# A change to a kernel

A Trainium2 kernel in Tile. Each change is traced through the code before it is run; then its result is given, and at the end why.

## The inputs

From the reference program:

~~~python
D_MODEL = 1024
BATCH = 1
SEQ = 256
DEPTH = 2
GRID_W = 64
CTX_LEN = 256
MLA_HEADS = 8
QK_NOPE = 64
QK_ROPE = 32
V_HEAD = 64
Q_LORA = 384
KV_LORA = 256
AXIS_ROPE = QK_ROPE // 2
ROPE_BASE = 10000.0
Q_BLOCK = 128
FNET_GROUPS = 4
FNET_GROUP_W = 64
FNET_W = FNET_GROUPS * FNET_GROUP_W
HYENA_W = 256
HYENA_CONV = 3
FILTER_EMB = 33
FILTER_ORDER = 64
DECAY_TARGET = 1e-2
FAST_DECAY_PCT = 0.3
SLOW_DECAY_PCT = 1.5
MLA_W = MLA_HEADS * V_HEAD
MIX_W = MLA_W + FNET_W + HYENA_W
OFF_Q = 0
OFF_KV = OFF_Q + Q_LORA
OFF_KR = OFF_KV + KV_LORA
OFF_F = OFF_KR + QK_ROPE
OFF_H = OFF_F + FNET_W
IN_W = OFF_H + 3 * HYENA_W
D_FF = 4 * D_MODEL
N_MOD = 6
EPS = 1e-6
N_MIXERS = 3
D_FF_2 = 4 * D_MODEL
NORM_EPS = 1e-6
DN_K_HEADS = 8
DN_V_HEADS = 16
DN_HEAD_K = 128
DN_HEAD_V = 128
DN_GROUP = DN_V_HEADS // DN_K_HEADS
DN_K_DIM = DN_K_HEADS * DN_HEAD_K
DN_V_DIM = DN_V_HEADS * DN_HEAD_V
DN_QKV_DIM = 2 * DN_K_DIM + DN_V_DIM
DN_IN_DIM = DN_QKV_DIM + DN_V_DIM + 4 * DN_V_HEADS
def setup_inputs(seed=0):
    out = dict(first_inputs(seed))
    for name, value in second_inputs(seed + 1).items():
        if name != "x":
            out[name + "_2"] = value
    return out
def setup_inputs(seed=0):
    import zlib
    import numpy as np
    out = dict(_drawn_inputs(seed))
    spreads = {}
    factors = {'ctx': 3.406,
     'norm1_g': 3.678,
     'q_norm_g': 8.0,
     'kv_norm_g': 8.0,
     'hy_conv_b': 8.0,
     'hy_b1': 8.0,
     'hy_freq': 8.0,
     'hy_b2': 8.0,
     'norm_mix_g_2': 5.967,
     'norm_ffn_g_2': 4.451,
     'dn_norm_g_2': 8.0,
     'gla_gate_b2_2': 5.646,
     'gla_norm_g_2': 8.0}
    for name, (base, spread) in spreads.items():
        noise = np.random.default_rng([zlib.crc32(name.encode()), seed]).standard_normal(out[name].shape)
        drawn = base * np.exp(spread * noise) if base else spread * noise
        out[name] = jnp.asarray(drawn.astype(out[name].dtype))
    for name, factor in factors.items():
        out[name] = (out[name] * factor).astype(out[name].dtype)
    return out
~~~

## The kernel

This version passes the check below. Parts that the changes do not touch are left out, as marked.

~~~python
import math
from contextlib import ExitStack
import numpy as np
import concourse.bass as bass
import concourse.tile as tile
from concourse import mybir
F32 = mybir.dt.float32
F32R = mybir.dt.float32r
BF16 = mybir.dt.bfloat16
AF = mybir.ActivationFunctionType
ALU = mybir.AluOpType
AX = mybir.AxisListType.X
PSUM = bass.MemoryType.PSUM
DRAM = bass.MemoryType.DRAM
P = 128
L = 256
EPS = 1e-6
NEG = -1e30
def _c(a):
    return np.ascontiguousarray(a)
def _tiles(w):
    k, m = w.shape
    return _c(w.reshape(k // P, P, m // P, P).transpose(2, 1, 0, 3))
def _moving(w):
    return _c(w.reshape(4, 2, P, 12, 512).transpose(3, 0, 2, 1, 4))
def _slabs(w):
    return _c(w.reshape(8, 4, P, 4, 256).transpose(0, 3, 2, 1, 4))
def _fm(v):
    return _c(v.reshape(-1, P).T)
def _tok(x):
    return _c(x.reshape(L, 8, P).transpose(2, 1, 0))
_SW = np.concatenate([np.arange(8, 16), np.arange(0, 8), np.arange(24, 32), np.arange(16, 24)])
def _constants():
# ... lines 34 to 47 left out
        same = (i[:, None] // (2 * s)) == (i[None, :] // (2 * s))
# ... lines 49 to 51 left out
    gm[0, :, 7] = gm[1, :, 7] = np.eye(P)
    c["k_gm"] = _c(gm.transpose(1, 0, 2, 3))
    sel = np.zeros((P, 2))
    for g in range(4):
        sel[32 * g, 0] = sel[32 * g + 1, 1] = 1
    c["k_sel"] = sel
    dup = np.zeros((64, P))
    for k in range(64):
        dup[k, k % 32 :: 32] = 1
    c["k_dup"] = dup
    a64 = 2 * np.pi * np.outer(np.arange(64), np.arange(64)) / 64
    cs = np.zeros((P, 2, P))
    for g in range(2):
        s = slice(64 * g, 64 * g + 64)
        cs[s, 0, s] = np.cos(a64) / 128
        cs[s, 1, s] = np.sin(a64) / 128
# ... lines 68 to 93 left out
    col = np.tile(np.arange(64, dtype=f32), 4)
# ... lines 95 to 102 left out
    one = np.ones((64, 2 * L))
    c["k_rq"] = np.stack([np.concatenate([one, co, si], 0), np.concatenate([co, si, one], 0)], 1)
    return {k: _c(v.astype(np.float32)) for k, v in c.items()}
def host_arrays(i):
# ... lines 107 to 154 left out
    a["dwin"] = _tiles(np.concatenate(cols, 1))
# ... lines 156 to 160 left out
    a["dad"] = _c(np.stack([i["dn_a_log_2"][0].reshape(32), i["dn_dt_bias_2"][0].reshape(32)], 1))
    a["dng"] = _c(i["dn_norm_g_2"][0].reshape(P, 1))
    w = i["dn_w_out_2"][0]
    a["dwout"] = _c(w.reshape(4, 4, P, 4, 256).transpose(0, 3, 2, 1, 4))
# ... lines 165 to 177 left out
class Net:
    def __init__(self, ctx, tc, a, out, dbg):
        self.tc, self.nc, self.a, self.out, self.dbg = tc, tc.nc, a, out, dbg
        pool = lambda n, b, **k: ctx.enter_context(tc.tile_pool(name=n, bufs=b, **k))
        self.cp = pool("cst", 1)
        self.wp = pool("wts", 3)
        self.ap = pool("act", 1)
        self.sp = pool("sml", 2)
        self.ps = pool("psum", 1, space=PSUM)
        self.dp = pool("scr", 2, space=DRAM)
        self.n = 0
    def dump(self, name, ap):
        if self.dbg and name in self.dbg:
            self.nc.sync.dma_start(self.dbg[name], ap)
    def mm_ps(self):
        return self.ps.tile([P, 512], F32, tag="mm", bufs=3, name="mm")
    def a_ps(self):
        return self.ps.tile([P, 512], F32, tag="a", bufs=4, name="aps")
    def g(self, n=512):
        return self.gp.tile([P, 512], F32, tag="g", bufs=self.ng, name="g")[:, :n]
    def r(self, n=512):
        return self.rp.tile([P, 512], F32R, tag="r", bufs=self.nr, name="r")[:, :n]
    def pair(self, src, n=512):
        if n <= 256:
            t = self.r()
            hi, lo = t[:, :n], t[:, 256 : 256 + n]
        else:
            hi, lo = self.r(), self.r()
        self.split(hi[:, :n], lo[:, :n], src)
        return hi, lo
    def const(self, name, pool=None, dt=F32):
        src = self.a[name]
        t = (pool or self.cp).tile(list(src.shape), dt, name=name, tag=name, bufs=1)
        self.nc.sync.dma_start(t, src)
        return t
    def split(self, hi, lo, src):
        self.nc.scalar.copy(hi, src)
        self.nc.vector.tensor_tensor(lo, src, hi.bitcast(F32), ALU.subtract)
    def weight(self, src):
        shp = list(src.shape)
        raw = self.wp.tile(shp, F32, tag="wr", bufs=3, name="wr")
        self.nc.sync.dma_start(raw, src)
        hi = self.wp.tile(shp, F32R, tag="wh", bufs=3, name="wh")
        lo = self.wp.tile(shp, F32R, tag="wl", bufs=3, name="wl")
        self.split(hi, lo, raw)
        return hi, lo
    def mm3(self, ps, w, rhs, n0, n1):
        wh, wl = w
        mm = self.nc.tensor.matmul
        last = len(rhs) - 1
        for k, (rh, rl) in enumerate(rhs):
            mm(ps, wh[:, k, :], rh[:, n0:n1], start=k == 0, stop=False)
            mm(ps, wh[:, k, :], rl[:, n0:n1], start=False, stop=False)
            mm(ps, wl[:, k, :], rh[:, n0:n1], start=False, stop=k == last)
    def lin(self, src, rhs, n0, n1):
        w = self.weight(src)
        ps = self.mm_ps()
        self.mm3(ps[:, : n1 - n0], w, rhs, n0, n1)
        return ps[:, : n1 - n0]
    def silu_c(self, name):
        nc = self.nc
        raw = self.cp.tile([P, 8, 2], F32, name=name, tag=name)
        nc.sync.dma_start(raw, self.a[name])
        t = self.cp.tile([P, 8, 32], F32, name=name + "s", tag=name + "s")
        nc.gpsimd.memset(t, 0.0)
        nc.scalar.activation(t[:, :, 0:2], raw, AF.Silu)
        return t
    def modulation(self, wname, bname, cs, tag):
        nc = self.nc
        bias = self.cp.tile([P, 48], F32, name=bname, tag=bname)
        nc.sync.dma_start(bias, self.a[bname])
        mod = self.cp.tile([P, 48, 2], F32, name="mod" + tag, tag="mod" + tag)
        def chunk(cc):
            ps = self.ps.tile([P, 512], F32, tag="md", bufs=1, name="md")
            for q in range(4):
                raw = self.wp.tile([P, 2, 512], F32, tag="wm", bufs=3, name="wm")
                nc.sync.dma_start(raw, self.a[wname][cc, q])
                for k in range(2):
                    c = 2 * (q % 2) + k
                    nc.tensor.matmul(ps[32 * c : 32 * c + 32], cs[:, 2 * q + k, :], raw[:, k, :],
                                     start=q < 2, stop=q > 1, tile_position=(0, 32 * c))
            ev = self.g()
            nc.scalar.copy(ev, ps)
            po = self.a_ps()
            for j in range(4):
                nc.tensor.matmul(po[:, 2 * j : 2 * j + 2], ev[:, 128 * j : 128 * j + 128], self.sel, start=True, stop=True)
            nc.vector.tensor_tensor(mod[:, 4 * cc : 4 * cc + 4, :], po[:, :8].rearrange("p (a b) -> p a b", b=2),
                                    bias[:, 4 * cc : 4 * cc + 4].unsqueeze(2).to_broadcast([P, 4, 2]), ALU.add)
        return mod, chunk
    def gscale(self, mod, ch, gname, tag):
        nc = self.nc
        g = self.cp.tile([P, 8], F32, name=gname, tag=gname)
        nc.sync.dma_start(g, self.a[gname])
        t = self.cp.tile([P, 8, 2], F32, name="gs" + tag, tag="gs" + tag)
        nc.vector.tensor_scalar(t, mod[:, 8 * ch : 8 * ch + 8, :], 1.0, None, ALU.add)
        nc.vector.tensor_tensor(t, t, g.unsqueeze(2).to_broadcast([P, 8, 2]), ALU.mult)
        return t
    def rsqrt(self, a, shp, tag):
        nc = self.nc
        r = self.sp.tile(shp, F32, tag="rsr" + tag, name="rsr")
        y = self.sp.tile(shp, F32, tag="rsy" + tag, name="rsy")
        t = self.sp.tile(shp, F32, tag="rst" + tag, name="rst")
        nc.vector.reciprocal(r, a)
        nc.scalar.activation(y, r, AF.Sqrt)
        nc.vector.tensor_tensor(t, y, y, ALU.mult)
        nc.vector.tensor_tensor(t, t, a, ALU.mult)
        nc.vector.tensor_scalar(t, t, -0.5, 1.5, ALU.mult, ALU.add)
        nc.vector.tensor_tensor(y, y, t, ALU.mult)
        return y, r
    def token_mean(self, sq, nb, d, tag):
        nc = self.nc
        ps = self.a_ps()
        for b in range(nb):
            nc.tensor.matmul(ps[:, b : b + 1], sq[:, P * b : P * b + P], self.ones[:, 0:1], start=True, stop=True)
        a = self.sp.tile([P, nb], F32, tag="tm" + tag, name="tm")
        nc.vector.tensor_scalar(a, ps[:, :nb], 1.0 / d, EPS, ALU.mult, ALU.add)
        return a
    def bcast(self, y, nb):
        ps = self.a_ps()
        for b in range(nb):
            self.nc.tensor.matmul(ps[:, P * b : P * b + P], y[:, b : b + 1].to_broadcast([P, P]), self.ident, start=True, stop=True)
        return ps[:, : P * nb]
    def stream_rstd(self, xs, n0, n1):
        nc = self.nc
        n = n1 - n0
        acc = self.g(n)
        nc.scalar.activation(acc, xs[:, 0, n0:n1], AF.Square)
        for k in range(1, 8):
            t = self.g(n)
            nc.scalar.activation(t, xs[:, k, n0:n1], AF.Square)
            nc.vector.tensor_tensor(acc, acc, t, ALU.add)
        a = self.token_mean(acc, n // P, 1024.0, "n")
        y, _ = self.rsqrt(a, [P, n // P], f"n{n}")
        return self.bcast(y, n // P)
    def norm_mod(self, xs, streams, gs, mod, shch, tag="h"):
        nc = self.nc
        n0, n1 = streams[0][0], streams[-1][1]
        rs = self.stream_rstd(xs, n0, n1)
        out = []
        for k in range(8):
            t = self.g(n1 - n0)
            nc.vector.tensor_tensor(t, xs[:, k, n0:n1], rs, ALU.mult)
            hi, lo = self.r(), self.r()
            for (c0, c1, v) in streams:
                sl = t[:, c0 - n0 : c1 - n0]
                nc.vector.tensor_scalar(sl, sl, gs[:, k, v : v + 1], mod[:, 8 * shch + k, v : v + 1], ALU.mult, ALU.add)
            self.split(hi[:, n0:n1], lo[:, n0:n1], t)
            out.append((hi, lo))
        return out
    def residual(self, xs, m, ps, mod, gch, streams, n0):
        for (c0, c1, v) in streams:
            self.nc.vector.scalar_tensor_tensor(xs[:, m, c0:c1], ps[:, c0 - n0 : c1 - n0], mod[:, 8 * gch + m, v : v + 1],
                                                xs[:, m, c0:c1], ALU.mult, ALU.add)
    def mlp(self, xs, h, w1, w2, mod, gch, streams):
        nc = self.nc
        n0, n1 = streams[0][0], streams[-1][1]
        n = n1 - n0
        for s in range(8):
            hid = []
            for m in range(4):
                ps = self.lin(self.a[w1][4 * s + m], h, n0, n1)
                t = self.g(n)
                nc.scalar.activation(t, ps, AF.Relu)
                nc.vector.tensor_tensor(t, t, ps, ALU.mult)
                hid.append(self.pair(t, n))
            for mp in range(4):
                wh, wl = self.weight(self.a[w2][s, mp])
                for m in range(2):
                    c = slice(P * m, P * m + P)
                    ps = self.mm_ps()[:, :n]
                    self.mm3(ps, (wh[:, :, c], wl[:, :, c]), hid, 0, n)
                    self.residual(xs, 2 * mp + m, ps, mod, gch, streams, n0)
            self.background(1)
    def pools(self, st, ng, nr):
        self.n += 1
        self.ng, self.nr = ng, nr
        self.gp = st.enter_context(self.tc.tile_pool(name=f"gen{self.n}", bufs=1))
        self.rp = st.enter_context(self.tc.tile_pool(name=f"rnd{self.n}", bufs=1))
    def background(self, n):
        for _ in range(n):
            if self.bg:
                self.bg.pop(0)()
    def sin_rr(self, dst, ps, b, f, shp):
        nc = self.nc
        t = self.g()[: shp[0], : shp[1]]
        r = self.g()[: shp[0], : shp[1]]
        nc.vector.tensor_scalar(t, ps, b, f, ALU.add, ALU.mult)
        nc.vector.tensor_scalar(r, t, 1.0 / (2 * math.pi), 12582912.0, ALU.mult, ALU.add)
        nc.vector.tensor_scalar(r, r, -12582912.0, None, ALU.add)
        for cst in (6.28125, 0.0019350051879882812, 3.019916050561733e-07):
            nc.vector.scalar_tensor_tensor(t, r, -cst, t, ALU.mult, ALU.add)
        nc.vector.tensor_scalar(t, t, 3.1415925, -3.1415925, ALU.min, ALU.max)
        nc.scalar.activation(dst, t, AF.Sin)
    def hyena_filter(self, l):
        nc, a = self.nc, self.a
        sp = self.sp
        def ld(n):
            t = sp.tile(list(a[n].shape), F32, tag="hf" + n[:-2], bufs=1, name=n)
            nc.sync.dma_start(t, a[n])
            return t
        w1, w2, hv = ld(f"hw1_{l}"), ld(f"hw2_{l}"), ld(f"hv_{l}")
# ... lines 379 to 387 left out
        ps = self.a_ps()
# ... lines 389 to 391 left out
        ps = self.a_ps()
# ... lines 393 to 395 left out
        hd = [self.g(), self.g()]
# ... lines 397 to 410 left out
        kf = self.fp.tile([P, 3, 2, 256], F32, name="kf", tag="kf")
# ... lines 412 to 431 left out
    def first_layer(self, l, xs, mod, kf):
        nc, a, tc = self.nc, self.a, self.tc
        K = self.k
        ap, sp = self.ap, self.sp
        both = l == 0
        NS = 2 if both else 1
        N = 256 * NS
        st = [(0, 256, 0), (256, 512, 1)]
        ost = st[:NS]
        def small(n):
            t = self.cp.tile(list(a[n].shape), F32, name=n, tag=n)
            nc.sync.dma_start(t, a[n])
            return t
        hcw, hcb, hd = small(f"hcw_{l}"), small(f"hcb_{l}"), small(f"hd_{l}")
        qg, kvg = small(f"qg_{l}"), small(f"kvg_{l}")
        gs = self.gscale(mod, 1, f"g1_{l}", f"1_{l}")
        h = self.norm_mod(xs, st, gs, mod, 0)
        win = a[f"win_{l}"]
# ... lines 450 to 475 left out
        ps = self.lin(win[10], h, 0, 512)
        krt = sp.tile([64, 512], F32, tag="krt", bufs=1, name="krt")
# ... lines 478 to 480 left out
        ykv, _ = self.rsqrt(av, [P, 4], "n512")
# ... lines 482 to 497 left out
        yq, _ = self.rsqrt(aq, [P, N // P], f"n{N}")
        rq = sp.tile([P, N // P], F32, tag="rq", bufs=1, name="rq")
        nc.vector.tensor_scalar(rq, yq, 1.0 / math.sqrt(96.0), None, ALU.mult)
        cat = [None] * 8
        def put(i, ps):
            cat[i] = self.pair(ps, N)
        zt = [self.g(N), self.g(N)]
# ... lines 505 to 515 left out
        Y = [[self.g(N), self.g(N)] for _ in range(2)]
        for k in range(2):
# ... lines 518 to 522 left out
            A, B, D = (kf[:, j, k].unsqueeze(1).to_broadcast([P, NS, 256]) for j in range(3))
            v3 = lambda t: t.rearrange("p (s c) -> p s c", c=256)
            t0, t1 = self.g(N), self.g(N)
            y0, y1 = Y[0][k], Y[1][k]
# ... lines 527 to 545 left out
        pf = [[self.g(), self.g()] for _ in range(NS)]
        for s in range(NS):
            for t in range(2):
                pp = self.a_ps()
# ... lines 550 to 553 left out
        for c in range(2):
            po = self.a_ps()
            for s in range(NS):
                n = 0
                for t in range(2):
                    for j, cn in ((0, "k_cl"), (1, "k_sl")):
                        nc.tensor.matmul(po[:, 256 * s : 256 * s + 256], pf[s][t][:, 256 * c + P * j : 256 * c + P * j + P], K[cn][:, t],
                                         start=n == 0, stop=n == 3)
                        n += 1
            put(4 + c, po[:, :N])
        pk = self.a_ps()
        nc.tensor.matmul(pk, K["k_dup"], krt, start=True, stop=True)
        krd = self.g()
        nc.scalar.copy(krd, pk)
        wv = self.weight(a[f"wuv_{l}"])
        V = [self.g() for _ in range(4)]
# ... lines 570 to 579 left out
        for hh in range(8):
# ... lines 581 to 591 left out
            for s in range(NS):
                k0 = 0 if s == 0 else 256
                nk = (512 - k0) // P
                PT = [self.g().rearrange("p (k q) -> p k q", q=256) for _ in range(nk // 2)]
                for qb in range(2):
# ... lines 597 to 600 left out
                    st4 = sp.tile([P, 4], F32, tag="smx", bufs=3, name="smx")
# ... lines 602 to 619 left out
        for m in range(8):
            w = self.weight(a[f"wout_{l}"][m])
            ps = self.mm_ps()[:, :N]
            order = [6, 7, 4, 5, 0, 1, 2, 3]
# ... lines 624 to 628 left out
            self.residual(xs, m, ps, mod, 2, ost, 0)
        self.dump(f"mix{l}", xs)
        gs = self.gscale(mod, 4, f"g2_{l}", f"2_{l}")
        h = self.norm_mod(xs, ost, gs, mod, 3)
        self.mlp(xs, h, f"w1_{l}", f"w2_{l}", mod, 5, ost)
        self.dump(f"lay{l}", xs)
    def deltanet(self, xs, mod):
        nc, a, ap, sp = self.nc, self.a, self.dn, self.sp
        mm = nc.tensor.matmul
        st = [(0, 256, 0), (256, 512, 1)]
        gs = self.gscale(mod, 1, "ng_0", "3")
        h = self.norm_mod(xs, st, gs, mod, 0)
        C = lambda ch: slice(P * ch, P * ch + P)
        U = self.const("k_u", ap)
# ... lines 643 to 646 left out
        dmb = ap.tile([P, 2, P], BF16, name="dmb", tag="dmb")
        idb = ap.tile([P, P], BF16, name="idb", tag="idb")
# ... lines 649 to 653 left out
        for j in range(2):
            t = ap.tile([P, 2, 260], F32, name=f"dpad{j}", tag=f"dpad{j}")
# ... lines 656 to 658 left out
        XX = ap.tile([P, 2, 256], F32, name="XX", tag="XX")
        nc.gpsimd.memset(XX, 0.0)
        X = XX[:, 0].rearrange("p (r c) -> p r c", c=16)
        nc.gpsimd.memset(XX[:, 0, ::17], 1.0)
        ps = self.lin(a["dwin"][0], h, 0, 512)
        gb, t0, t1 = self.g()[:64], self.g()[:32], self.g()[:32]
        nea = sp.tile([32, 1], F32, tag="nea", bufs=1, name="nea")
# ... lines 666 to 670 left out
        nc.scalar.activation(t1, t1, AF.Ln, bias=1.0)
# ... lines 672 to 677 left out
        gt = ap.tile([P, 4, 64], F32, name="gt", tag="gt")
# ... lines 679 to 684 left out
        W4 = lambda n: ap.tile([P, 2, 4, 16], F32, name=n, tag=n)
# ... lines 686 to 695 left out
        KD = 8 * P
        Tf, TbT, TfT, Tb = 0, 1, 2, 3
        og = []
        for hd in range(8):
            win = a["dwin"]
            kq = ap.tile([P, 2, 512], F32, tag="kq", bufs=2, name="kq")
            vf = []
            for j in range(4):
# ... lines 704 to 715 left out
                else:
                    nc.scalar.activation(acc, acc, AF.Silu)
                    vf.append(acc)
            zs = []
            for j in range(2):
                ps = self.lin(win[5 + 6 * hd + j], h, 0, 512)
                z = self.g()
                nc.scalar.activation(z, ps, AF.Silu)
                zs.append(z)
# ... lines 725 to 730 left out
            a8 = sp.tile([P, 8], F32, tag="a8", name="a8")
            nc.vector.tensor_scalar(a8, pn[:, :8], EPS, None, ALU.add)
            y8, r8 = self.rsqrt(a8, [P, 8], "8")
            nk = sp.tile([P, 4], F32, tag="nk", name="nk")
            nc.vector.tensor_tensor(nk, a8[:, :4], y8[:, :4], ALU.mult)
            rqs = sp.tile([P, 4], F32, tag="rqs", name="rqs")
            nc.vector.tensor_scalar(rqs, y8[:, 4:], 128.0 ** -0.5, None, ALU.mult)
            mb = sp.tile([P, 2, 4, 2], F32, tag="mb", name="mb")
            mbt = sp.tile([P, 2, 4, 2], F32, tag="mbt", name="mbt")
# ... lines 740 to 757 left out
            D = []
            Mt = ap.tile([P, 4, 2, 2, P], F32, tag="Mt", name="Mt")
# ... lines 760 to 776 left out
            din = self.dp.tile([8, 16, 256], F32, tag="din", name="din")
            Mv = Mt.rearrange("p c d v i -> p (c d v) i")
            for b in range(8):
                B = slice(16 * b, 16 * b + 16)
                nc.sync.dma_start(din[b].rearrange("s (r c) -> r s c", c=16), Mv[B, :, B])
            dv = din.rearrange("b (c d v) x -> d (b c) v x", c=4, d=2)
            nl = self.g(256)
            N = self.g(256)
            nc.sync.dma_start(nl[0:64], dv[0])
            nc.sync.dma_start(N[64:128], dv[1])
            N3 = N.rearrange("p (r c) -> p r c", c=16)
            nc.scalar.copy(N3[0:64], nl[0:64].rearrange("p (r c) -> p c r", c=16))
            pr = self.g(256)
            for i in range(1, 16):
# ... lines 791 to 794 left out
            TT = ap.tile([P, 4, 8, P], F32, tag="TT", name="TT")
            nc.gpsimd.memset(TT, 0.0)
            dout = self.dp.tile([8, 32, 256], F32, tag="dout", name="dout")
# ... lines 798 to 802 left out
            for b in range(8):
                B = slice(16 * b, 16 * b + 16)
                nc.sync.dma_start(TTv[B, :, B], dout[b].rearrange("s (r c) -> r s c", c=16))
            nc.vector.tensor_tensor(Mt[:, :, 0], Mt[:, :, 0], Mt[:, :, 1], ALU.add)
            def mix(base, dk, p, np_, s):
                t0 = TT[:, base, p]
                return bass.AP(t0.tensor, t0.offset, [list(t0.ap[0]), [2 * s, np_ * P // (2 * s)], [s + dk * KD, 2], [1, s]])
            def cols(t, par, s):
                return t.rearrange("p (q two c) -> p q two c", two=2, c=s)[:, :, par]
            for lv in range(3):
                s = 16 << lv
                for hf in range(2):
# ... lines 815 to 820 left out
                    Y = self.g()
                    nc.scalar.copy(Y, py)
                    FT = self.g()
# ... lines 824 to 838 left out
            S = None
            ot = [self.g(), self.g()]
            seen = set()
            for step in range(4):
                Sn = self.g() if step < 3 else None
                for d in range(2):
# ... lines 845 to 847 left out
                    if step:
                        pks = self.a_ps()
                        mm(pks[:, :256], ks(0), S[:, 256 * d : 256 * d + 256], start=True, stop=True)
                        mm(pks[:, 256:], ks(1), S[:, 256 * d : 256 * d + 256], start=True, stop=True)
                        r = self.g(256)
                        for v in range(2):
                            nc.vector.scalar_tensor_tensor(r[:, C(v)], pks[:, C(v)], sc(neG, v), vt[v][:, C(ch)], ALU.mult, ALU.add)
                    ptr = self.a_ps()
                    vA, vS = self.g(256), self.g(256)
# ... lines 857 to 865 left out
                    if step:
                        tq = self.g(256)
# ... lines 868 to 887 left out
                S = Sn
            ss = sp.tile([P, 4, 2], F32, tag="ss", name="ss")
            junk = self.g(P)
# ... lines 891 to 897 left out
            so = sp.tile([P, 4, 2], F32, tag="so", name="so")
# ... lines 899 to 903 left out
            for v in range(2):
# ... lines 905 to 907 left out
                nc.vector.scalar_tensor_tensor(zs[v], pt, dng[:, 0:1], zs[v], ALU.mult, ALU.mult)
                og.append(self.pair(zs[v]))
            if hd % 2 == 1:
                for mp in range(4):
                    wh, wl = self.weight(a["dwout"][hd // 2, mp])
                    for m in range(2):
                        c = slice(P * m, P * m + P)
                        ps = self.mm_ps()
                        self.mm3(ps, (wh[:, :, c], wl[:, :, c]), og, 0, 512)
                        self.residual(xs, 2 * mp + m, ps, mod, 2, st, 0)
                og = []
        self.dump("smix0", xs)
        gs = self.gscale(mod, 4, "fg_0", "4")
        h = self.norm_mod(xs, st, gs, mod, 3)
        self.mlp(xs, h, "f1_0", "f2_0", mod, 5, st)
        self.dump("slay0", xs)
    def gla(self, xs, mod):
        nc, a, ap, sp = self.nc, self.a, self.dn, self.sp
        mm = nc.tensor.matmul
        st = [(0, 256, 0), (256, 512, 1)]
        C = lambda b: slice(P * b, P * b + P)
        gs = self.gscale(mod, 1, "ng_1", "5")
# ... lines 930 to 934 left out
        win = a["gwin"]
        ps = self.lin(win[0], h, 0, 512)
        low = self.g()[:32]
        nc.scalar.copy(low, ps[:32])
        kf = []
# ... lines 940 to 952 left out
        og = []
        for hd in range(4):
# ... lines 955 to 978 left out
            for d in range(2):
# ... lines 980 to 988 left out
                cum = ap.tile([P, 2, 257], F32, tag="cum", bufs=3, name="cum")
# ... lines 990 to 993 left out
                tot = sp.tile([P, 2], F32, tag="tot", name="tot")
# ... lines 995 to 1019 left out
                LV = ap.tile([P, 8, 256], F32, tag="LV", bufs=2, name="LV")
# ... lines 1021 to 1030 left out
                LF = LV.rearrange("p l t -> p (l t)")
# ... lines 1032 to 1067 left out
            ss = sp.tile([P, 2], F32, tag="gss", name="gss")
# ... lines 1069 to 1087 left out
        for m in range(8):
            ps = self.lin(a["gwout"][m], og, 0, 256)
            self.residual(xs, m, ps, mod, 2, st[:1], 0)
        self.dump("smix1", xs)
        gs = self.gscale(mod, 4, "fg_1", "6")
        h = self.norm_mod(xs, st[:1], gs, mod, 3)
        self.mlp(xs, h, "f1_1", "f2_1", mod, 5, st[:1])
        self.dump("slay1", xs)
    def run(self):
        nc, a = self.nc, self.a
        self.k = {}
        self.ident = self.const("k_id")
        self.sel = self.const("k_sel")
        self.ones = self.cp.tile([P, P], F32, name="ones", tag="ones")
        nc.gpsimd.memset(self.ones, 1.0)
        xs = self.ap.tile([P, 8, 512], F32, tag="xs", name="xs")
        cs = self.silu_c("cv")
        cs2 = self.silu_c("cv2")
        nc.sync.dma_start(xs[:, :, 0:256], a["x"])
        nc.sync.dma_start(xs[:, :, 256:512], a["ctx"])
        self.bg = []
        with ExitStack() as st:
            if not (self.dbg and "skip1" in self.dbg):
                self.pools(st, 25, 26)
                self.first_block(st, xs, cs, cs2)
        mods2 = [self.modulation(f"amod_{l}", f"abmod_{l}", cs2, f"b{l}") for l in range(2)]
        nc.sync.dma_start(xs[:, :, 256:512], a["ctx2"])
        with ExitStack() as st:
            self.pools(st, 19, 24)
            for l in range(2):
                for cc in range(12):
                    mods2[l][1](cc)
            self.dn = st.enter_context(self.tc.tile_pool(name="dn", bufs=1))
            self.deltanet(xs, mods2[0][0])
        with ExitStack() as st:
            self.pools(st, 22, 26)
            self.dn = st.enter_context(self.tc.tile_pool(name="gl", bufs=1))
            self.gla(xs, mods2[1][0])
        nc.sync.dma_start(self.out, xs[:, :, 0:256])
    def first_block(self, st, xs, cs, cs2):
        nc = self.nc
        self.fp = st.enter_context(self.tc.tile_pool(name="fst", bufs=1))
        for n in ("k_fc", "k_f1", "k_iz", "k_cs", "k_cl", "k_sl", "k_rq", "k_dup"):
            self.k[n] = self.const(n, self.fp)
        self.pads = []
        for j in range(2):
            t = self.fp.tile([P, 2, 258], F32, name=f"pad{j}", tag=f"pad{j}")
            nc.gpsimd.memset(t[:, :, 0:1], 0.0)
            nc.gpsimd.memset(t[:, :, 257:258], 0.0)
            self.pads.append(t)
        mods = [self.modulation(f"wmod_{l}", f"bmod_{l}", cs, f"a{l}") for l in range(2)]
        kf = self.hyena_filter(0)
        for cc in range(12):
            mods[0][1](cc)
        self.dump("mod0", mods[0][0])
        self.first_layer(0, xs, mods[0][0], kf)
        kf = self.hyena_filter(1)
        for cc in range(12):
            mods[1][1](cc)
        self.first_layer(1, xs, mods[1][0], kf)
        fng = self.cp.tile([P, 8], F32, name="fng", tag="fng")
        nc.sync.dma_start(fng, self.a["fng"])
        rs = self.stream_rstd(xs, 0, 256)
        for k in range(8):
            nc.vector.scalar_tensor_tensor(xs[:, k, :256], xs[:, k, :256], fng[:, k : k + 1], rs, ALU.mult, ALU.mult)
        self.dump("fin", xs)
def build(tc, a, out, dbg=None):
    with ExitStack() as ctx:
        Net(ctx, tc, a, out, dbg).run()
def kernel(**inputs):
    import concourse.bacc as bacc
    from concourse.bass_utils import run_bass_kernel_spmd
    nc = bacc.Bacc("TRN2", target_bir_lowering=False, num_devices=1)
    arrays = host_arrays({k: np.asarray(v) for k, v in inputs.items()})
    aps = {k: nc.dram_tensor(k, v.shape, mybir.dt.from_np(v.dtype), kind="ExternalInput").ap() for k, v in arrays.items()}
    out = nc.dram_tensor("out", (P, 8, L), F32, kind="ExternalOutput").ap()
    with tile.TileContext(nc) as tc:
        build(tc, aps, out)
    r = run_bass_kernel_spmd(nc, [arrays], core_ids=[0])
    o = r.results[0]["out"]
    return np.ascontiguousarray(o.transpose(2, 1, 0).reshape(1, L, 1024))
~~~

## The check

Each version is built for the chip and then run in the instruction-level simulator with its race detector on. The run must end, and the outputs must be finite and agree with the reference within bounds. A version can fail by a data race, a semaphore race, a deadlock, NaN or inf, wrong values, a read of memory that it has not written, or a refusal by the build. The simulator fills memory that was never written with NaN and refuses most reads of bytes that still belong to an earlier tile. Tile gives a tile its slot at its first write; tiles of one tag take their slots in the order in which the code first writes them, while other ready work may be reordered; a deadlock over slots is found when the kernel is built.

## Change 1, to the kernel above

~~~diff
--- before.py
+++ after.py
@@ -22,9 +22,9 @@
     k, m = w.shape
     return _c(w.reshape(k // P, P, m // P, P).transpose(2, 1, 0, 3))
 def _moving(w):
-    return _c(w.reshape(4, 2, P, 12, 512).transpose(3, 0, 2, 1, 4))
+    return _c(w.reshape(8, P, 6, 1024).transpose(2, 0, 1, 3))
 def _slabs(w):
-    return _c(w.reshape(8, 4, P, 4, 256).transpose(0, 3, 2, 1, 4))
+    return _c(w.reshape(4, 8, P, 8, P).transpose(0, 3, 2, 1, 4))
 def _fm(v):
     return _c(v.reshape(-1, P).T)
 def _tok(x):
@@ -51,9 +51,9 @@
         gm[1, :, n] = gm[0, :, n].T
     gm[0, :, 7] = gm[1, :, 7] = np.eye(P)
     c["k_gm"] = _c(gm.transpose(1, 0, 2, 3))
-    sel = np.zeros((P, 2))
+    sel = np.zeros((P, 8))
     for g in range(4):
-        sel[32 * g, 0] = sel[32 * g + 1, 1] = 1
+        sel[32 * g, 2 * g] = sel[32 * g + 1, 2 * g + 1] = 1
     c["k_sel"] = sel
     dup = np.zeros((64, P))
     for k in range(64):
@@ -161,7 +161,7 @@
     a["dad"] = _c(np.stack([i["dn_a_log_2"][0].reshape(32), i["dn_dt_bias_2"][0].reshape(32)], 1))
     a["dng"] = _c(i["dn_norm_g_2"][0].reshape(P, 1))
     w = i["dn_w_out_2"][0]
-    a["dwout"] = _c(w.reshape(4, 4, P, 4, 256).transpose(0, 3, 2, 1, 4))
+    a["dwout"] = _c(w.reshape(8, 2, P, 2, 512).transpose(0, 3, 2, 1, 4))
     w = i["gla_w_in_2"][0]
     lw = w[:, 3072:]
     a["gwin"] = _tiles(np.concatenate([lw, lw, lw, lw, w[:, 512:1024], w[:, :512], w[:, 2048:3072]], 1))
@@ -186,6 +186,8 @@
         self.ps = pool("psum", 1, space=PSUM)
         self.dp = pool("scr", 2, space=DRAM)
         self.n = 0
+        self.nw = 2
+        self.bg = []
     def dump(self, name, ap):
         if self.dbg and name in self.dbg:
             self.nc.sync.dma_start(self.dbg[name], ap)
@@ -195,6 +197,8 @@
         return self.ps.tile([P, 512], F32, tag="a", bufs=4, name="aps")
     def g(self, n=512):
         return self.gp.tile([P, 512], F32, tag="g", bufs=self.ng, name="g")[:, :n]
+    def e(self, n=256):
+        return self.gp.tile([P, 256], F32, tag="e", bufs=self.ne, name="e")[:, :n]
     def r(self, n=512):
         return self.rp.tile([P, 512], F32R, tag="r", bufs=self.nr, name="r")[:, :n]
     def pair(self, src, n=512):
@@ -215,10 +219,10 @@
         self.nc.vector.tensor_tensor(lo, src, hi.bitcast(F32), ALU.subtract)
     def weight(self, src):
         shp = list(src.shape)
-        raw = self.wp.tile(shp, F32, tag="wr", bufs=3, name="wr")
+        raw = self.wp.tile(shp, F32, tag="wr", bufs=4, name="wr")
         self.nc.sync.dma_start(raw, src)
-        hi = self.wp.tile(shp, F32R, tag="wh", bufs=3, name="wh")
-        lo = self.wp.tile(shp, F32R, tag="wl", bufs=3, name="wl")
+        hi = self.wp.tile(shp, F32R, tag="wh", bufs=self.nw, name="wh")
+        lo = self.wp.tile(shp, F32R, tag="wl", bufs=self.nw, name="wl")
         self.split(hi, lo, raw)
         return hi, lo
     def mm3(self, ps, w, rhs, n0, n1):
@@ -249,20 +253,19 @@
         mod = self.cp.tile([P, 48, 2], F32, name="mod" + tag, tag="mod" + tag)
         def chunk(cc):
             ps = self.ps.tile([P, 512], F32, tag="md", bufs=1, name="md")
-            for q in range(4):
-                raw = self.wp.tile([P, 2, 512], F32, tag="wm", bufs=3, name="wm")
-                nc.sync.dma_start(raw, self.a[wname][cc, q])
-                for k in range(2):
-                    c = 2 * (q % 2) + k
-                    nc.tensor.matmul(ps[32 * c : 32 * c + 32], cs[:, 2 * q + k, :], raw[:, k, :],
-                                     start=q < 2, stop=q > 1, tile_position=(0, 32 * c))
-            ev = self.g()
-            nc.scalar.copy(ev, ps)
-            po = self.a_ps()
-            for j in range(4):
-                nc.tensor.matmul(po[:, 2 * j : 2 * j + 2], ev[:, 128 * j : 128 * j + 128], self.sel, start=True, stop=True)
-            nc.vector.tensor_tensor(mod[:, 4 * cc : 4 * cc + 4, :], po[:, :8].rearrange("p (a b) -> p a b", b=2),
-                                    bias[:, 4 * cc : 4 * cc + 4].unsqueeze(2).to_broadcast([P, 4, 2]), ALU.add)
+            for k in range(8):
+                raw = self.wp.tile([P, 1024], F32, tag="wr", bufs=4, name="wm")
+                nc.sync.dma_start(raw, self.a[wname][cc, k])
+                for c in range(4):
+                    nc.tensor.matmul(ps[32 * c : 32 * c + 32, :256], cs[:, k, :], raw[:, 256 * c : 256 * c + 256],
+                                     start=k == 0, stop=k == 7, tile_position=(0, 32 * c))
+            ev = self.g(256)
+            nc.scalar.copy(ev, ps[:, :256])
+            for t in range(2):
+                nc.tensor.matmul(ps[:, 256 + 8 * t : 264 + 8 * t], ev[:, 128 * t : 128 * t + 128], self.sel, start=True, stop=True)
+            nc.vector.tensor_tensor(mod[:, 8 * cc : 8 * cc + 8, :].rearrange("p (g t) v -> p t g v", t=2),
+                                    ps[:, 256:272].rearrange("p (t g v) -> p t g v", t=2, v=2),
+                                    bias[:, 8 * cc : 8 * cc + 8].rearrange("p (g t) -> p t g", t=2).unsqueeze(3).to_broadcast([P, 2, 4, 2]), ALU.add)
         return mod, chunk
     def gscale(self, mod, ch, gname, tag):
         nc = self.nc
@@ -328,29 +331,30 @@
         for (c0, c1, v) in streams:
             self.nc.vector.scalar_tensor_tensor(xs[:, m, c0:c1], ps[:, c0 - n0 : c1 - n0], mod[:, 8 * gch + m, v : v + 1],
                                                 xs[:, m, c0:c1], ALU.mult, ALU.add)
+    def ffn(self, xs, g, w1, w2, mod, tag, streams):
+        with ExitStack() as st:
+            self.pools(st, 10, 2, 38)
+            gs = self.gscale(mod, 4, g, tag)
+            h = self.norm_mod(xs, streams, gs, mod, 3)
+            self.mlp(xs, h, w1, w2, mod, 5, streams)
     def mlp(self, xs, h, w1, w2, mod, gch, streams):
         nc = self.nc
         n0, n1 = streams[0][0], streams[-1][1]
         n = n1 - n0
-        for s in range(8):
+        for s in range(4):
             hid = []
-            for m in range(4):
-                ps = self.lin(self.a[w1][4 * s + m], h, n0, n1)
+            for m in range(8):
+                ps = self.lin(self.a[w1][8 * s + m], h, n0, n1)
                 t = self.g(n)
                 nc.scalar.activation(t, ps, AF.Relu)
                 nc.vector.tensor_tensor(t, t, ps, ALU.mult)
                 hid.append(self.pair(t, n))
-            for mp in range(4):
-                wh, wl = self.weight(self.a[w2][s, mp])
-                for m in range(2):
-                    c = slice(P * m, P * m + P)
-                    ps = self.mm_ps()[:, :n]
-                    self.mm3(ps, (wh[:, :, c], wl[:, :, c]), hid, 0, n)
-                    self.residual(xs, 2 * mp + m, ps, mod, gch, streams, n0)
-            self.background(1)
-    def pools(self, st, ng, nr):
+            for m in range(8):
+                ps = self.lin(self.a[w2][s, m], hid, 0, n)
+                self.residual(xs, m, ps, mod, gch, streams, n0)
+    def pools(self, st, ng, ne, nr):
         self.n += 1
-        self.ng, self.nr = ng, nr
+        self.ng, self.ne, self.nr = ng, ne, nr
         self.gp = st.enter_context(self.tc.tile_pool(name=f"gen{self.n}", bufs=1))
         self.rp = st.enter_context(self.tc.tile_pool(name=f"rnd{self.n}", bufs=1))
     def background(self, n):
@@ -501,6 +505,7 @@
         cat = [None] * 8
         def put(i, ps):
             cat[i] = self.pair(ps, N)
+        self.background(2)
         zt = [self.g(N), self.g(N)]
         zf = []
         for c in range(2):
@@ -520,7 +525,7 @@
                 nc.tensor.matmul(pc[:, :N], K["k_fc"][:, t, P * k : P * k + P], zt[t], start=t == 0, stop=t == 1)
             for t in range(2):
                 nc.tensor.matmul(pz[:, :N], K["k_f1"][:, t, P * k : P * k + P], zt[t], start=t == 0, stop=t == 1)
-            A, B, D = (kf[:, j, k].unsqueeze(1).to_broadcast([P, NS, 256]) for j in range(3))
+            A, B, D = (kf[0][:, j, k].unsqueeze(1).to_broadcast([P, NS, 256]) for j in range(3))
             v3 = lambda t: t.rearrange("p (s c) -> p s c", c=256)
             t0, t1 = self.g(N), self.g(N)
             y0, y1 = Y[0][k], Y[1][k]
@@ -543,6 +548,7 @@
             nc.vector.scalar_tensor_tensor(z, z, hd[:, c : c + 1], py[:, :N], ALU.mult, ALU.add)
             nc.vector.tensor_tensor(z, z, u[c], ALU.mult)
             put(6 + c, z)
+        self.background(2)
         pf = [[self.g(), self.g()] for _ in range(NS)]
         for s in range(NS):
             for t in range(2):
@@ -561,6 +567,7 @@
                                          start=n == 0, stop=n == 3)
                         n += 1
             put(4 + c, po[:, :N])
+        self.background(2)
         pk = self.a_ps()
         nc.tensor.matmul(pk, K["k_dup"], krt, start=True, stop=True)
         krd = self.g()
@@ -617,6 +624,7 @@
                                      start=kt == 0, stop=kt == nk - 1)
             if hh % 2 == 1:
                 put(hh // 2, pav[:, :N])
+                self.background(1)
         for m in range(8):
             w = self.weight(a[f"wout_{l}"][m])
             ps = self.mm_ps()[:, :N]
@@ -628,10 +636,6 @@
                 nc.tensor.matmul(ps, w[1][:, k, :], rh[:, :N], start=False, stop=n == 7)
             self.residual(xs, m, ps, mod, 2, ost, 0)
         self.dump(f"mix{l}", xs)
-        gs = self.gscale(mod, 4, f"g2_{l}", f"2_{l}")
-        h = self.norm_mod(xs, ost, gs, mod, 3)
-        self.mlp(xs, h, f"w1_{l}", f"w2_{l}", mod, 5, ost)
-        self.dump(f"lay{l}", xs)
     def deltanet(self, xs, mod):
         nc, a, ap, sp = self.nc, self.a, self.dn, self.sp
         mm = nc.tensor.matmul
@@ -695,9 +699,8 @@
         self.dump("gt", gt)
         KD = 8 * P
         Tf, TbT, TfT, Tb = 0, 1, 2, 3
-        og = []
-        for hd in range(8):
-            win = a["dwin"]
+        win = a["dwin"]
+        def project(hd):
             kq = ap.tile([P, 2, 512], F32, tag="kq", bufs=2, name="kq")
             vf = []
             for j in range(4):
@@ -716,12 +719,21 @@
                 else:
                     nc.scalar.activation(acc, acc, AF.Silu)
                     vf.append(acc)
-            zs = []
-            for j in range(2):
-                ps = self.lin(win[5 + 6 * hd + j], h, 0, 512)
-                z = self.g()
-                nc.scalar.activation(z, ps, AF.Silu)
-                zs.append(z)
+            return kq, vf
+        def write_out(hd, og):
+            for mq in range(2):
+                wh, wl = self.weight(a["dwout"][hd, mq])
+                for m in range(4):
+                    c = slice(P * m, P * m + P)
+                    ps = self.mm_ps()
+                    self.mm3(ps, (wh[:, :, c], wl[:, :, c]), og, 0, 512)
+                    self.residual(xs, 4 * mq + m, ps, mod, 2, st, 0)
+            if hd > 0:
+                self.background(1)
+        nxt = project(0)
+        for hd in range(8):
+            og = []
+            kq, vf = nxt
             pn = self.a_ps()
             for j in range(2):
                 s = self.g()
@@ -780,13 +792,19 @@
                 B = slice(16 * b, 16 * b + 16)
                 nc.sync.dma_start(din[b].rearrange("s (r c) -> r s c", c=16), Mv[B, :, B])
             dv = din.rearrange("b (c d v) x -> d (b c) v x", c=4, d=2)
-            nl = self.g(256)
-            N = self.g(256)
+            nl = self.e()
+            N = self.e()
             nc.sync.dma_start(nl[0:64], dv[0])
             nc.sync.dma_start(N[64:128], dv[1])
             N3 = N.rearrange("p (r c) -> p r c", c=16)
             nc.scalar.copy(N3[0:64], nl[0:64].rearrange("p (r c) -> p c r", c=16))
-            pr = self.g(256)
+            zs = []
+            for j in range(2):
+                ps = self.lin(win[5 + 6 * hd + j], h, 0, 512)
+                z = self.g()
+                nc.scalar.activation(z, ps, AF.Silu)
+                zs.append(z)
+            pr = self.e()
             for i in range(1, 16):
                 p3 = pr[:, : i * i].rearrange("p (c j) -> p c j", j=i)
                 nc.vector.tensor_tensor(p3, N3[:, i : i + 1, 0:i].to_broadcast([P, i, i]), X[:, 0:i, 0:i].rearrange("p j c -> p c j"), ALU.mult)
@@ -849,11 +867,11 @@
                         pks = self.a_ps()
                         mm(pks[:, :256], ks(0), S[:, 256 * d : 256 * d + 256], start=True, stop=True)
                         mm(pks[:, 256:], ks(1), S[:, 256 * d : 256 * d + 256], start=True, stop=True)
-                        r = self.g(256)
+                        r = self.e()
                         for v in range(2):
                             nc.vector.scalar_tensor_tensor(r[:, C(v)], pks[:, C(v)], sc(neG, v), vt[v][:, C(ch)], ALU.mult, ALU.add)
                     ptr = self.a_ps()
-                    vA, vS = self.g(256), self.g(256)
+                    vA, vS = self.e(), self.e()
                     for v in range(2):
                         rr = r[:, C(v)] if step else vt[v][:, C(ch)]
                         mm(ptr[:, C(v)], TT[:, TbT if d else TfT, 2 * ch + v], rr, start=True, stop=True)
@@ -864,7 +882,7 @@
                         mm(ptr[:, 256 + P * v : 384 + P * v], D[ch][:, C(2 * d + v)], vA[:, C(v)], start=True, stop=True)
                     o = ot[ch // 2][:, 256 * (ch % 2) : 256 * (ch % 2) + 256]
                     if step:
-                        tq = self.g(256)
+                        tq = self.e()
                         for v in range(2):
                             nc.scalar.mul(tq[:, C(v)], pks[:, 256 + P * v : 384 + P * v], sc(eG, v))
                         if ch in seen:
@@ -887,7 +905,7 @@
                             nc.scalar.copy(so, pu[:, :256])
                 S = Sn
             ss = sp.tile([P, 4, 2], F32, tag="ss", name="ss")
-            junk = self.g(P)
+            junk = self.e(P)
             for ch in range(4):
                 for v in range(2):
                     nc.scalar.activation(junk, ot[ch // 2][:, 256 * (ch % 2) + P * v : 256 * (ch % 2) + P * v + P], AF.Square,
@@ -907,20 +925,10 @@
                     nc.tensor.transpose(pt[:, C(ch)], ot[ch // 2][:, 256 * (ch % 2) + P * v : 256 * (ch % 2) + P * v + P], self.ident)
                 nc.vector.scalar_tensor_tensor(zs[v], pt, dng[:, 0:1], zs[v], ALU.mult, ALU.mult)
                 og.append(self.pair(zs[v]))
-            if hd % 2 == 1:
-                for mp in range(4):
-                    wh, wl = self.weight(a["dwout"][hd // 2, mp])
-                    for m in range(2):
-                        c = slice(P * m, P * m + P)
-                        ps = self.mm_ps()
-                        self.mm3(ps, (wh[:, :, c], wl[:, :, c]), og, 0, 512)
-                        self.residual(xs, 2 * mp + m, ps, mod, 2, st, 0)
-                og = []
+            if hd < 7:
+                nxt = project(hd + 1)
+            write_out(hd, og)
         self.dump("smix0", xs)
-        gs = self.gscale(mod, 4, "fg_0", "4")
-        h = self.norm_mod(xs, st, gs, mod, 3)
-        self.mlp(xs, h, "f1_0", "f2_0", mod, 5, st)
-        self.dump("slay0", xs)
     def gla(self, xs, mod):
         nc, a, ap, sp = self.nc, self.a, self.dn, self.sp
         mm = nc.tensor.matmul
@@ -1089,10 +1097,6 @@
             ps = self.lin(a["gwout"][m], og, 0, 256)
             self.residual(xs, m, ps, mod, 2, st[:1], 0)
         self.dump("smix1", xs)
-        gs = self.gscale(mod, 4, "fg_1", "6")
-        h = self.norm_mod(xs, st[:1], gs, mod, 3)
-        self.mlp(xs, h, "f1_1", "f2_1", mod, 5, st[:1])
-        self.dump("slay1", xs)
     def run(self):
         nc, a = self.nc, self.a
         self.k = {}
@@ -1106,27 +1110,54 @@
         nc.sync.dma_start(xs[:, :, 0:256], a["x"])
         nc.sync.dma_start(xs[:, :, 256:512], a["ctx"])
         self.bg = []
+        mods2 = self.mods2 = [self.modulation(f"amod_{l}", f"abmod_{l}", cs2, f"b{l}") for l in range(2)]
+        both, one = [(0, 256, 0), (256, 512, 1)], [(0, 256, 0)]
+        job = lambda m, cc: lambda: m[1](cc)
+        if not (self.dbg and "skip1" in self.dbg):
+            mods = [self.modulation(f"wmod_{l}", f"bmod_{l}", cs, f"a{l}") for l in range(2)]
+            for l in range(2):
+                with ExitStack() as st:
+                    self.pools(st, 24, 2, 26)
+                    self.first_consts(st)
+                    kf = self.hyena_filter(l)
+                    if l == 0:
+                        for cc in range(2):
+                            mods[0][1](cc)
+                        self.bg = [job(mods[0], cc) for cc in range(2, 6)] + [job(mods[1], cc) for cc in range(6)]
+                    else:
+                        self.bg = [job(mods2[0], cc) for cc in range(6)]
+                    self.first_layer(l, xs, mods[l][0], [kf])
+                    self.background(99)
+                self.ffn(xs, f"g2_{l}", f"w1_{l}", f"w2_{l}", mods[l][0], f"2_{l}", one if l else both)
+                self.dump(f"lay{l}", xs)
         with ExitStack() as st:
+            self.pools(st, 24, 12, 20)
             if not (self.dbg and "skip1" in self.dbg):
-                self.pools(st, 25, 26)
-                self.first_block(st, xs, cs, cs2)
-        mods2 = [self.modulation(f"amod_{l}", f"abmod_{l}", cs2, f"b{l}") for l in range(2)]
-        nc.sync.dma_start(xs[:, :, 256:512], a["ctx2"])
-        with ExitStack() as st:
-            self.pools(st, 19, 24)
-            for l in range(2):
-                for cc in range(12):
-                    mods2[l][1](cc)
+                fng = self.cp.tile([P, 8], F32, name="fng", tag="fng")
+                nc.sync.dma_start(fng, a["fng"])
+                rs = self.stream_rstd(xs, 0, 256)
+                for k in range(8):
+                    nc.vector.scalar_tensor_tensor(xs[:, k, :256], xs[:, k, :256], fng[:, k : k + 1], rs, ALU.mult, ALU.mult)
+            else:
+                for cc in range(6):
+                    mods2[0][1](cc)
+            nc.sync.dma_start(xs[:, :, 256:512], a["ctx2"])
+            self.bg = [job(mods2[1], cc) for cc in range(6)]
             self.dn = st.enter_context(self.tc.tile_pool(name="dn", bufs=1))
             self.deltanet(xs, mods2[0][0])
+            self.background(99)
+        self.ffn(xs, "fg_0", "f1_0", "f2_0", mods2[0][0], "4", both)
+        self.dump("slay0", xs)
         with ExitStack() as st:
-            self.pools(st, 22, 26)
+            self.pools(st, 22, 4, 26)
             self.dn = st.enter_context(self.tc.tile_pool(name="gl", bufs=1))
             self.gla(xs, mods2[1][0])
+        self.ffn(xs, "fg_1", "f1_1", "f2_1", mods2[1][0], "6", one)
+        self.dump("slay1", xs)
         nc.sync.dma_start(self.out, xs[:, :, 0:256])
-    def first_block(self, st, xs, cs, cs2):
+    def first_consts(self, st):
         nc = self.nc
-        self.fp = st.enter_context(self.tc.tile_pool(name="fst", bufs=1))
+        self.fp = st.enter_context(self.tc.tile_pool(name=f"fst{self.n}", bufs=1))
         for n in ("k_fc", "k_f1", "k_iz", "k_cs", "k_cl", "k_sl", "k_rq", "k_dup"):
             self.k[n] = self.const(n, self.fp)
         self.pads = []
@@ -1135,22 +1166,6 @@
             nc.gpsimd.memset(t[:, :, 0:1], 0.0)
             nc.gpsimd.memset(t[:, :, 257:258], 0.0)
             self.pads.append(t)
-        mods = [self.modulation(f"wmod_{l}", f"bmod_{l}", cs, f"a{l}") for l in range(2)]
-        kf = self.hyena_filter(0)
-        for cc in range(12):
-            mods[0][1](cc)
-        self.dump("mod0", mods[0][0])
-        self.first_layer(0, xs, mods[0][0], kf)
-        kf = self.hyena_filter(1)
-        for cc in range(12):
-            mods[1][1](cc)
-        self.first_layer(1, xs, mods[1][0], kf)
-        fng = self.cp.tile([P, 8], F32, name="fng", tag="fng")
-        nc.sync.dma_start(fng, self.a["fng"])
-        rs = self.stream_rstd(xs, 0, 256)
-        for k in range(8):
-            nc.vector.scalar_tensor_tensor(xs[:, k, :256], xs[:, k, :256], fng[:, k : k + 1], rs, ALU.mult, ALU.mult)
-        self.dump("fin", xs)
 def build(tc, a, out, dbg=None):
     with ExitStack() as ctx:
         Net(ctx, tc, a, out, dbg).run()
~~~

### Trace

1. Hunks in order.
 - `_moving`, `_slabs` and `dwout`: new DRAM layouts.
 - `k_sel` grows to [128,8].
 - `Net` gains `nw`, `bg` and `e()` (tag `e`, 1 KiB).
 - `weight`: `wr` 4 slots, `wh`/`wl` 2 slots.
 - `chunk`: 1024 columns per trip, one `md` bank, raw tiles in tag `wr`.
 - `ffn` opens its own pools; `mlp` runs 4 slabs of 8.
 - `first_layer`: `background` calls, and `kf[0]`.
 - `deltanet`: `project`, `write_out`, later `zs`, and `e` tiles.
 - `gla`: tail moved out.
 - `run`: stages reordered, constants reloaded per layer.

2. `_moving` reshapes a 1024 x 6144 matrix to (8,128,6,1024) and transposes it to [6,8,128,1024]. `self.a[wname][cc, k]` is then [128,1024], with rows 128k..128k+127 and columns 1024cc onward. The old layout paired rows of block 2q+k with `cs[:, 2q+k]`; the new one pairs block k with `cs[:, k, :]`. This agrees.

3. Do the four column tiles disturb each other in bank `md`? Matmul c writes partitions 32c..32c+31, columns 0..255, with `start=k == 0`. The Trainium skill's PSUM page gives the zero region on trn2 as the bank times the written quadrants, so each start touches only its own quadrant. The k=1..7 trips accumulate and k=7 stops. `cs` has 32 columns, of which 2..31 are zero from the memset, so all 128 partitions of `ps[:, :256]` are written before `nc.scalar.copy(ev, ps[:, :256])`.

4. The selection matmuls then write columns 256..263 and 264..271 of the same bank with `start=True`. They clear bits over the whole bank, but the group in columns 0..255 is finished and already copied. The matmul reads `ev`, which the copy produces, so PE cannot write while ACT still reads. The second start clears the bits of the first result, not its data, and nothing accumulates there afterwards. The vector read depends on both writes. With `bufs=1`, the next chunk's first matmul waits for release of `md`, so no bank collision is left.

5. Index order: `sel[32g+v, 2g+v]=1` gives out[p, 2g+v] = ev[32g+v, 128t+p], which is column 256g+128t+p, block 2g+t of the chunk. The PSUM view is `(t g v)` with t=2, v=2 and hence g=4, from 16 columns. The destination view `(g t) v -> p t g v` places it at block 8cc+2g+t. The bias view has the same order and broadcasts to [P,2,4,2]. For cc=0 the blocks are 0..7; for cc=5 they are 40..47, the end of 48. One input is PSUM and one SBUF, legal for VectorE.

6. Are modulation values there before they are read? Layer 0 runs cc 0 and 1 before `first_layer`: shift 0 reads blocks 0..7 and scale 1 reads 8..15. The list then holds 4+6=10 jobs. Calls are 2+2+2, then 1 at hh=1,3,5,7, so 10 in all. `mods[0]` cc=2 is issued first, before the `wout` residual with gate 2. Channels 3, 4 and 5 are complete before `ffn`. Layer 1 finds `mods[1]` complete and its six jobs fill `mods2[0]`, which `deltanet` reads. In `deltanet`, `if hd > 0` gives seven calls for six `mods2[1]` jobs, finished before `gla`. `job` binds m and cc as arguments, so no late binding occurs.

7. `_slabs`: (4,8,P,8,P) to [4,8,P,8,P]; `[s, m]` is [P,8,P] with rows 1024s+128k+p. `hid[k]` comes from `w1` tile 8s+k, so s=0 uses tiles 0..7 and s=3 uses 24..31. Output block m is columns 128m onward. `lin` closes its group on `k == last` with last=7. Correct.

8. `dwout`: (8,2,P,2,512) to [8,2,P,2,512]. `[hd, mq]` holds rows 256hd+128k+p and columns 512mq onward. `og` has two pairs, v=0 and 1, matching k. Residual blocks 4mq+m run 0..7. Each head adds once.

9. Slots of `r`. In `ffn`, h takes 16; eight 512-wide pairs take 16 more, so 32 of 38 with room for the next slab's first pairs. In `deltanet`, h takes 16 and `og` takes 4, exactly 20. The next head's `og` waits for `write_out(hd)`, which is issued earlier and needs only `og`, weights and PSUM, so the wait ends. `project(hd+1)` before it visibly takes a `kq` slot (2 exist, and head hd-1's is dead) and `g` tiles. The lines 704 to 715 inside it are left out.

10. Slots of `wh`/`wl` at two: each printed user holds one weight pair until its matmuls finish, and `chunk` takes only `wr`, freed by its four matmuls. `wv` and unprinted attention weights could overlap only in left-out lines; no printed line shows three held.

11. Slots of `g`. `first_layer` drops from 25 to 24 and gains a transient `ev`, whose readers are the two selection matmuls in the same chunk, needing nothing later. The full live count cannot be formed because of left-out lines. In `deltanet`, 19 becomes 24 and the 256-wide tiles move out. Its `e` tiles `nl`, `N`, `pr`, then `r`, `vA`, `vS`, `tq` per direction fit in 12. `junk` is `self.e(P)`, 128 wide as before. All of `N` is written: lower half by the copy, upper by DMA.

12. Space. Weights were 9 x 4 + 3 x 4 = 48 KiB; now 16+8+8 = 32 KiB. First block: `gen`+`rnd` was 102 KiB, now 48+52 = 100, since nothing there calls `e()`. `deltanet`: 86 before, now 48+12+40 = 100, so with weights 134 becomes 132 KiB. `gla`: 96 stays 96, plus at most 4. `ffn`: 20+76 = 96 without `fst` or `dn`. `sel`'s row grows by 24 bytes, within the 32 bytes to which its slot was already padded. No phase exceeds its former total. PSUM is 3+4+1 = 8 banks.

13. Do reloaded constants go stale? Layer 1 opens `fst3` and `first_consts` rewrites every `self.k` entry and both pads before `hyena_filter(1)`; `kf` is made in the current `self.fp`. `first_layer` receives `[kf]` and the printed use is `kf[0][:, j, k]`. `ctx2` overwrites columns 256..511 of `xs`, ordered by tile dependencies after layer 0's reads and layer 1's context reads. `zs` is now computed after `N`, still before its multiply with `pt`.

14. The riskiest new access is the selection write into the live `md` bank, closed by its operand `ev`, which the copy out of that bank writes. Remaining doubt is over slots: the unprinted `g` and weight lifetimes in `first_layer`. Every printed index, flag and count agrees, so the forecast is a pass.

Verdict before the run: it passes the check (chance of passing: 83 in 100).

### Result

The version passed the check.

## Why change 1 passed

A near version deadlocked:

~~~text
DeadlockException: Deadlock detected!
Tile r_17433 (needed by I-17435, InstTensorCopy from kernel.py::218) is waiting for a slot of tag 'r' (without tag= or offset=, a tile's tag is its name) of pool 'rnd2' (bufs=20); all of that tag's slots are held by r_17261, r_17262, r_17269, r_17270, r_17277, r_17278, r_17285, r_17286, r_17293, r_17294, r_17301, r_17302, r_17309, r_17310, r_17317, r_17318, r_17357, r_17358, r_17395, r_17396.
Tile wh_17549 (needed by I-17551, InstTensorCopy from kernel.py::218) is waiting for a slot of tag 'wh' (without tag= or offset=, a tile's tag is its name) of pool 'wts' (bufs=2); all of that tag's slots are held by wh_17477, wh_17513.
[cut]
~~~

From that version to this one (the hunks that bear on the fault; 6 others are left out):

~~~diff
--- before.py
+++ after.py
@@ -332,23 +332,25 @@
             self.nc.vector.scalar_tensor_tensor(xs[:, m, c0:c1], ps[:, c0 - n0 : c1 - n0], mod[:, 8 * gch + m, v : v + 1],
                                                 xs[:, m, c0:c1], ALU.mult, ALU.add)
+    def ffn(self, xs, g, w1, w2, mod, tag, streams):
+        with ExitStack() as st:
+            self.pools(st, 10, 2, 38)
+            gs = self.gscale(mod, 4, g, tag)
+            h = self.norm_mod(xs, streams, gs, mod, 3)
+            self.mlp(xs, h, w1, w2, mod, 5, streams)
     def mlp(self, xs, h, w1, w2, mod, gch, streams):
         nc = self.nc
         n0, n1 = streams[0][0], streams[-1][1]
         n = n1 - n0
-        for s in range(8):
+        for s in range(4):
             hid = []
-            for m in range(4):
-                ps = self.lin(self.a[w1][4 * s + m], h, n0, n1)
+            for m in range(8):
+                ps = self.lin(self.a[w1][8 * s + m], h, n0, n1)
                 t = self.g(n)
                 nc.scalar.activation(t, ps, AF.Relu)
                 nc.vector.tensor_tensor(t, t, ps, ALU.mult)
                 hid.append(self.pair(t, n))
-            for mp in range(4):
-                wh, wl = self.weight(self.a[w2][s, mp])
-                for m in range(2):
-                    c = slice(P * m, P * m + P)
-                    ps = self.mm_ps()[:, :n]
-                    self.mm3(ps, (wh[:, :, c], wl[:, :, c]), hid, 0, n)
-                    self.residual(xs, 2 * mp + m, ps, mod, gch, streams, n0)
+            for m in range(8):
+                ps = self.lin(self.a[w2][s, m], hid, 0, n)
+                self.residual(xs, m, ps, mod, gch, streams, n0)
     def pools(self, st, ng, ne, nr):
         self.n += 1
@@ -914,18 +926,8 @@
                 nc.vector.scalar_tensor_tensor(zs[v], pt, dng[:, 0:1], zs[v], ALU.mult, ALU.mult)
                 og.append(self.pair(zs[v]))
-            for mq in range(2):
-                wh, wl = self.weight(a["dwout"][hd, mq])
-                for m in range(4):
-                    c = slice(P * m, P * m + P)
-                    ps = self.mm_ps()
-                    self.mm3(ps, (wh[:, :, c], wl[:, :, c]), og, 0, 512)
-                    self.residual(xs, 4 * mq + m, ps, mod, 2, st, 0)
-            if hd > 0:
-                self.background(1)
+            if hd < 7:
+                nxt = project(hd + 1)
+            write_out(hd, og)
         self.dump("smix0", xs)
-        gs = self.gscale(mod, 4, "fg_0", "4")
-        h = self.norm_mod(xs, st, gs, mod, 3)
-        self.mlp(xs, h, "f1_0", "f2_0", mod, 5, st)
-        self.dump("slay0", xs)
     def gla(self, xs, mod):
         nc, a, ap, sp = self.nc, self.a, self.dn, self.sp
@@ -1114,25 +1112,51 @@
         self.bg = []
         mods2 = self.mods2 = [self.modulation(f"amod_{l}", f"abmod_{l}", cs2, f"b{l}") for l in range(2)]
-        with ExitStack() as st:
-            if not (self.dbg and "skip1" in self.dbg):
-                self.pools(st, 24, 2, 26)
-                self.first_block(st, xs, cs, cs2)
-        nc.sync.dma_start(xs[:, :, 256:512], a["ctx2"])
+        both, one = [(0, 256, 0), (256, 512, 1)], [(0, 256, 0)]
+        job = lambda m, cc: lambda: m[1](cc)
+        if not (self.dbg and "skip1" in self.dbg):
+            mods = [self.modulation(f"wmod_{l}", f"bmod_{l}", cs, f"a{l}") for l in range(2)]
+            for l in range(2):
+                with ExitStack() as st:
+                    self.pools(st, 24, 2, 26)
+                    self.first_consts(st)
+                    kf = self.hyena_filter(l)
+                    if l == 0:
+                        for cc in range(2):
+                            mods[0][1](cc)
+                        self.bg = [job(mods[0], cc) for cc in range(2, 6)] + [job(mods[1], cc) for cc in range(6)]
+                    else:
+                        self.bg = [job(mods2[0], cc) for cc in range(6)]
+                    self.first_layer(l, xs, mods[l][0], [kf])
+                    self.background(99)
+                self.ffn(xs, f"g2_{l}", f"w1_{l}", f"w2_{l}", mods[l][0], f"2_{l}", one if l else both)
+                self.dump(f"lay{l}", xs)
         with ExitStack() as st:
             self.pools(st, 24, 12, 20)
-            if self.dbg and "skip1" in self.dbg:
+            if not (self.dbg and "skip1" in self.dbg):
+                fng = self.cp.tile([P, 8], F32, name="fng", tag="fng")
+                nc.sync.dma_start(fng, a["fng"])
+                rs = self.stream_rstd(xs, 0, 256)
+                for k in range(8):
+                    nc.vector.scalar_tensor_tensor(xs[:, k, :256], xs[:, k, :256], fng[:, k : k + 1], rs, ALU.mult, ALU.mult)
+            else:
                 for cc in range(6):
                     mods2[0][1](cc)
-            self.bg = [(lambda cc=cc: mods2[1][1](cc)) for cc in range(6)]
+            nc.sync.dma_start(xs[:, :, 256:512], a["ctx2"])
+            self.bg = [job(mods2[1], cc) for cc in range(6)]
             self.dn = st.enter_context(self.tc.tile_pool(name="dn", bufs=1))
             self.deltanet(xs, mods2[0][0])
+            self.background(99)
+        self.ffn(xs, "fg_0", "f1_0", "f2_0", mods2[0][0], "4", both)
+        self.dump("slay0", xs)
         with ExitStack() as st:
             self.pools(st, 22, 4, 26)
             self.dn = st.enter_context(self.tc.tile_pool(name="gl", bufs=1))
             self.gla(xs, mods2[1][0])
+        self.ffn(xs, "fg_1", "f1_1", "f2_1", mods2[1][0], "6", one)
+        self.dump("slay1", xs)
         nc.sync.dma_start(self.out, xs[:, :, 0:256])
-    def first_block(self, st, xs, cs, cs2):
+    def first_consts(self, st):
         nc = self.nc
-        self.fp = st.enter_context(self.tc.tile_pool(name="fst", bufs=1))
+        self.fp = st.enter_context(self.tc.tile_pool(name=f"fst{self.n}", bufs=1))
         for n in ("k_fc", "k_f1", "k_iz", "k_cs", "k_cl", "k_sl", "k_rq", "k_dup"):
             self.k[n] = self.const(n, self.fp)
~~~

The place most easily broken is the supply of `r` slots where an MLP runs on 512 columns. `norm_mod` keeps eight (hi, lo) pairs, 16 slots, through every `lin` on `h`. `self.pair(t, n)` at n = 512 takes two whole slots per hidden block.

The near version called `mlp` inside `deltanet`, in the pool opened with `self.pools(st, 24, 12, 20)`. Four hidden blocks need 16 + 8 = 24 slots against 20. Its message matches: `rnd2` has 20 slots, held by 16 tiles in eight pairs whose ids step by 8, plus two pairs, r_17357/r_17358 and r_17395/r_17396. The third pair, r_17433, waits. No `hid` pair can be freed until the `w2` matmuls have used all four. The `wh` wait is likely a consequence: the 36-step spacing of wh_17477, wh_17513 and wh_17549 fits the near version's `w2` loop, whose loaded weights wait for `hid`.

This version moves the MLP into `ffn`, whose `self.pools(st, 10, 2, 38)` covers 16 + 16 = 32. `deltanet` keeps 20, exactly 16 for `h` and 4 for `og`. The rule is Tile's slot rule, shown by the message and counted from the code: tiles that must be live together may not exceed `bufs`.

On a chip. No chip run of this version is shown, and a pass in the simulator leaves that open.

The trace in hindsight. The forecast was right. Step 9 decided it: 32 of 38 in `ffn` and "exactly 20" in `deltanet` both recount correctly. One clause there is false: `write_out(hd)` "needs only `og`, weights and PSUM". It also calls `self.residual`, which reads `mod` and updates `xs`, and then `self.background(1)` for hd > 0; its conclusion that the wait ends still holds. Steps 9 to 11 and 14 left lifetimes in omitted lines open; the pass settles that neither `g` nor `wh`/`wl` deadlocks in this build.

To carry over. When a stage is moved between tile pools or its slab is widened, add the operand tiles of one tag held throughout to those of that tag gathered before their first consumer, at full width, and compare the sum with that tag's `bufs` in the pool.
